# A change to a kernel

A Trainium2 kernel in raw Bass. Each change is traced through the code before it is run; then its result is given, and at the end why.

## The inputs

From the reference program:

~~~python
D_MODEL = 1024
BATCH = 1
SEQ = 512
DEPTH = 1
HEAD_DIM = 64
N_HEADS_A = 8
N_KV_A = 2
N_HEADS_B = 8
N_KV_B = 2
WIDTH_A = N_HEADS_A * HEAD_DIM
WIDTH_B = N_HEADS_B * HEAD_DIM
MIX_WIDTH = WIDTH_A + WIDTH_B
Q_BLOCK = 128
WINDOW = 128
GRID_W = 64
ROPE_THETA = 10000.0
EPS = 1e-6
D_FF = ((8 * D_MODEL + 3 * 256 - 1) // (3 * 256)) * 256
IN_COLS = (N_HEADS_A + 2 * N_KV_A + N_HEADS_B + 2 * N_KV_B) * HEAD_DIM
SPLITS = tuple(int(s) for s in np.cumsum([WIDTH_A, N_KV_A * HEAD_DIM, N_KV_A * HEAD_DIM,
                                           WIDTH_B, N_KV_B * HEAD_DIM])[:])
CHUNK = 64
MIX_WIDTH_2 = D_MODEL
ATTN_WIDTH = MIX_WIDTH_2 // 2
N_HEADS = 8
HEAD_DIM_2 = ATTN_WIDTH // N_HEADS
POOL_WIDTH = MIX_WIDTH_2 - ATTN_WIDTH
POOL_WINDOWS = (2, 4, 8, 16)
N_POOL_GROUPS = len(POOL_WINDOWS)
POOL_GROUP = POOL_WIDTH // N_POOL_GROUPS
IN_WIDTH = 3 * ATTN_WIDTH + N_HEADS + POOL_WIDTH
D_FF_2 = -(-(8 * D_MODEL) // (3 * 256)) * 256
def setup_inputs(seed=0):
    out = dict(first_inputs(seed))
    for name, value in second_inputs(seed + 1).items():
        if name != "x":
            out[name + "_2"] = value
    return out
def setup_inputs(seed=0):
    import zlib
    import numpy as np
    out = dict(_drawn_inputs(seed))
    spreads = {}
    factors = {'sink_b': 8.0}
    for name, (base, spread) in spreads.items():
        noise = np.random.default_rng([zlib.crc32(name.encode()), seed]).standard_normal(out[name].shape)
        drawn = base * np.exp(spread * noise) if base else spread * noise
        out[name] = __import__('jax').numpy.asarray(drawn.astype(out[name].dtype))
    for name, factor in factors.items():
        out[name] = (out[name] * factor).astype(out[name].dtype)
    return out
~~~

## The kernel

This version passes the check below. Parts that the changes do not touch are left out, as marked.

~~~python
from contextlib import ExitStack
import numpy as np
import concourse.bass as bass
from concourse import mybir
F32 = mybir.dt.float32
F32R = mybir.dt.float32r
BF16 = mybir.dt.bfloat16
ACT = mybir.ActivationFunctionType
ALU = mybir.AluOpType
P = 128
S = 512
D = 1024
# ... lines 13 to 18 left out
EPS = 1e-6
# ... lines 20 to 65 left out
STEPS = 4 * len(HEADS1)
# ... lines 67 to 122 left out
SUM_A = STEPS + TURN1 - 1
# ... lines 124 to 130 left out
RING_USES = [("sum", 0)]
for _t in range(TICK0, TICKS):
    RING_USES += [("middle", m) for m in MIDDLE if MIDDLE[m] == _t and m < 4]
    RING_USES += [("turn", _t - TURN1)] if 0 <= _t - TURN1 < STEPS else []
    RING_USES += [("sum", 1)] if _t == SUM_A else []
# ... lines 136 to 141 left out
def build(nc, x_in, w_in, wpool_in, cols_in, mats_in, rope_in, out):
    ctx = ExitStack()
    with ctx:
# ... lines 145 to 168 left out
        acc = place("acc", [P, S])
# ... lines 170 to 249 left out
        class Norm:
            def __init__(self, name, squared=True, added=True, summed=True):
# ... lines 252 to 255 left out
                if summed:
                    self.summed = sem(name + "_summed")
                    self.ready = sem(name + "_ready")
# ... lines 259 to 263 left out
        n_ga = Norm("n_groupA", squared=False)
        n_mp, n_fo = (Norm(n, summed=False) for n in ("n_mix", "n_down1"))
        n_in2, n_f2 = (Norm(n) for n in ("n_in2", "n_ffn2"))
        n_fin = Norm("n_final", summed=False)
# ... lines 268 to 304 left out
        class InPhase:
# ... lines 306 to 338 left out
            def low_count(self, m):
                return sum({"q": 2, "k": 2}.get(self.tiles[f][1], 1) for f in self.fins[:self.fin_count(m)])
# ... lines 341 to 365 left out
        def first_group(pe, c0, t0, h, order):
# ... lines 367 to 370 left out
            for k, j in order:
# ... lines 372 to 380 left out
                seen_j.add(j)
# ... lines 382 to 387 left out
        def sum_squares(pe, norm, n_added, source, bank, last=None):
# ... lines 389 to 393 left out
            ins.then_inc(norm.summed, 1)
        def down_last(name, half):
            return (banks[(TILE0[name] + KT - 1) % 4], banks[4])[half]
        def down_sum_begin(pe, full, half, bank):
            n = HALVES[half]
            pe.wait_ge(full.added, KT - 1)
            pe.matmul(bank[:, n], ones[:, :], acc[:, n], start=True, stop=False)
        def down_sum(pe, full, halves, half, bank):
# ... lines 402 to 405 left out
            pe.matmul(bank[:, n], ones[:, :], sw[:, (KT - 1) % 2, n], start=False, stop=True).then_inc(halves[half].summed, 1)
# ... lines 407 to 410 left out
        def pe_in(pe, ph):
# ... lines 412 to 419 left out
            for m in range(n + 4):
# ... lines 421 to 426 left out
                for what in ph.aux_at[m]:
                    kind, tile = what
                    a = ph.aux_index(what)
                    if a >= 2:
                        k2, t2 = ph.aux_order[a - 2]
                        if k2 == "sumsq":
                            pe.wait_ge(ph.norm.ready, 1)
# ... lines 434 to 438 left out
                    if kind == "sumsq":
                        pe.wait_ge(ph.norm.added, KT - 1)
                        pe.matmul(bank[:, :], ones[:, :], acc[:, :], start=True, stop=True).then_inc(ph.norm.summed, 1)
# ... lines 442 to 459 left out
        def vec_in(v, ph):
            n = len(ph.tiles)
            finished = 0
            for m in range(n + 5):
                if finished:
                    v.wait_ge(ph.fin.low, finished)
                if m < n:
# ... lines 467 to 471 left out
                    if m == 0:
                        v.wait_ge(ph.norm.ready, 1)
# ... lines 474 to 477 left out
                    v.tensor_tensor(tile_in(m)[rows, :], in_bank(ph, m)[rows, :], rstd[rows, :], ALU.mult)\
# ... lines 479 to 487 left out
                if 0 <= m - 4 < n and ph.tiles[m - 4][0] == "pool":
                    g = ph.tiles[m - 4][2]
                    v.wait_ge(ph.mix.high, g + 1)
                    v.scalar_tensor_tensor(ml[:, 4 + g, :], ph.aux_bank(("pool", m - 4))[:, :], col("pool_scale", g),
                                           mh[:, 4 + g, :].bitcast(F32), ALU.mult, ALU.subtract).then_inc(ph.mix.low, 1)
        def vec_work(v, ph, m):
            kind, what, i = ph.tiles[m]
            r = m % 2
            if kind == "pool":
# ... lines 497 to 503 left out
                while step < w:
# ... lines 505 to 507 left out
                    link(v, "v", v.tensor_tensor(o[:, step:S], src[:, step:S], src[:, 0:S - step], ALU.add))
                    src, step, turn = o, 2 * step, 1 - turn
                v.tensor_tensor(acc[:, 0:w], src[:, 0:w], cols[:, COLS["inv_count"]:COLS["inv_count"] + w], ALU.mult)\
                    .then_inc(v_link, 1)
                links["v"] += 1
                link(v, "v", v.scalar_tensor_tensor(tb[:, r, w:S], src[:, w:S], 1.0 / w, own[:, w:S], ALU.mult, ALU.subtract))
                v.tensor_tensor(tb[:, r, 0:w], acc[:, 0:w], own[:, 0:w], ALU.subtract).then_inc(ph.worked, 1)
            elif kind == "forget":
                v.wait_ge(bank_read, ph.t0 + m + 1)
                z, l, c = tile_in(m)[0:8, :], sw[0:8, r, :], tb[0:8, r, :]
                link(v, "v", v.tensor_scalar(z, z, col("b_forget", 0, slice(0, 8)), None, ALU.add))
                v.scalar_tensor_tensor(l, z, -1.0, z, ALU.mult, ALU.max).then_inc(ph.log, 1)
                v.wait_ge(ph.log, 3)
                link(v, "v", v.tensor_scalar(z, z, 0.0, None, ALU.min))
                link(v, "v", v.tensor_tensor_scan(c, z, l, 0.0, ALU.add, ALU.subtract))
                v.tensor_scalar(c, c, -1.0 / SCALE, None, ALU.mult).then_inc(ph.worked, 1)
# ... lines 524 to 604 left out
        def act_rstd(act, norm, bank, dst, count):
            act.wait_ge(norm.summed, 1)
            link(act, "a", act.activation(dst[:, :], bank[:, :], ACT.Ln, bias=col("eps"), scale=1.0 / count))
            act.activation(dst[:, :], dst[:, :], ACT.Exp, scale=-0.5).then_inc(norm.ready, 1)
# ... lines 609 to 652 left out
        def middle_bank(m):
            return ring_bank("middle", m) if m < 4 else bank1(m)
# ... lines 655 to 666 left out
        def ring_bank(what, x):
            return banks[4 + RING_USES.index((what, x)) % 2]
        def ring_free(pe, what, x):
            n = RING_USES.index((what, x))
            if n >= 2:
                last, y = RING_USES[n - 2]
                if last == "sum":
                    pe.wait_ge((n_x, n_ga)[y].ready, 1)
# ... lines 675 to 678 left out
        def pe_start(pe):
# ... lines 680 to 686 left out
            sum_squares(pe, n_x, KT, acc, ring_bank("sum", 0))
            for j in range(3):
                products(pe, bank1(j), j, [6, 7], hh, hl, 6, False, True).then_inc(used, 1)
        def pe_tick(pe, t):
# ... lines 691 to 711 left out
            if t == SUM_A:
                ring_free(pe, "sum", 1)
                sum_squares(pe, n_ga, 4, acc, ring_bank("sum", 1))
# ... lines 715 to 778 left out
        def pe_turn1(pe, n):
# ... lines 780 to 783 left out
            bank = ring_bank("turn", n)
# ... lines 785 to 801 left out
        def pe_out1(pe):
# ... lines 803 to 805 left out
            pe.wait_ge(n_ga.ready, 2)
# ... lines 807 to 814 left out
            pe.matmul(banks[6][:, :], ones[:, :], rh[:, :], start=False, stop=True).then_inc(n_gb.summed, 1)
            for d in range(3):
                out_piece(pe, d, 7).then_inc(used, 1)
            for u in range(3, len(UNITS)):
# ... lines 819 to 821 left out
                if u == 3:
                    pe.wait_ge(n_gb.ready, 1)
# ... lines 824 to 826 left out
                    if UNITS[u] == (5, 1) and k == 6:
                        half_sum(pe, 0, banks[6])
                    ins = out_piece(pe, u, k)
                ins.then_inc(first_half if half == 0 else used, 1)
        def half_sum(pe, half, bank):
            n = HALVES[half]
            pe.wait_ge(bank_read, TILE0["out1"] + UNITS.index((KT - 1, half)) + 1)
            pe.wait_ge(n_mh[half].added, 2)
            pe.matmul(bank[:, n], ones[:, :], acc[:, n], start=True, stop=False)
            pe.wait_ge(n_mh[half].squared, 3)
            pe.matmul(bank[:, n], ones[:, :], sw[:, (KT - 1) % 2, n], start=False, stop=True).then_inc(n_mh[half].summed, 1)
        def pe_halves(pe, c0, t0, h, half, order):
            n = HALVES[half]
            seen_k = -1
            for k, j in order:
                slot, bank = (c0 + j) % RING, banks[(t0 + j) % 4]
                first, last = (half, k) == (0, 0), (half, k) == (1, KT - 1)
                if first:
                    slot_wait(pe, c0 + j)
                if k > seen_k:
                    pe.wait_ge(h.low, KT * half + k + 1)
                    seen_k = k
                pe.matmul(bank[:, n], wh[:, slot, k, :], hh[:, k, n], start=first, stop=False, skip_group_check=True)
                pe.matmul(bank[:, n], wh[:, slot, k, :], hl[:, k, n], start=False, stop=False, skip_group_check=True)
                ins = pe.matmul(bank[:, n], wl[:, slot, k, :], hh[:, k, n], start=False, stop=last, skip_group_check=True)
                if last:
                    ins.then_inc(used, 1)
        def pe_gu1_first(pe):
            c0, t0 = CHUNK0["gu1"], TILE0["gu1"]
            pe.wait_ge(bank_read, t0 - 1)
            pe_halves(pe, c0, t0, h_ffn1, 0, [(k, j) for k in range(2) for j in range(2)] + [(k, 2) for k in range(2)]
                      + [(k, j) for k in (2, 3) for j in range(3)])
            half_sum(pe, 1, banks[7])
            pe_halves(pe, c0, t0, h_ffn1, 0, [(k, j) for k in (4, 5, 6) for j in range(3)] + [(k, 3) for k in range(7)]
                      + [(7, j) for j in range(4)])
            pe_halves(pe, c0, t0, h_ffn1, 1, [(k, j) for k in range(SPLIT) for j in range(4)]
                      + [(k, j) for j in range(4) for k in range(SPLIT, KT)])
        def vec_tick(v, t):
            if 0 <= t < STEPS:
                kind, qt, par, kt, vt, aux = HEADS1[t // 4]
                j, s = t % 4, t // 4
                lo, hi = key_range(kind, j)
                v.wait_ge(at1.scores, t + 1)
                if j == 0 and s >= PR1:
                    v.wait_ge(at1.turned, 4 * (s - PR1) + 4)
                v.tensor_scalar(pr1[:, s % PR1, j, lo * P:hi * P], banks[2 + t % 2][:, lo * P:hi * P], -SCALE,
                                negsink[:, aux:aux + 1] if kind == "window" else None,
                                ALU.mult, ALU.min, accum_out=negm[:, t % 8:t % 8 + 1]).then_inc(at1.maxed, 1)
            for m in V_TILES:
                if t == LOW[m, 0]:
                    vec_part1(v, m, 0)
            if 0 <= t - TURN1 < STEPS:
                n = t - TURN1
                q0, q1_ = query_range(HEADS1[n // 4][0], n % 4)
                v.wait_ge(at1.pt.high, n + 1)
                v.tensor_tensor(ptl[:, n % PT, q0 * P:q1_ * P], ring_bank("turn", n)[:, q0 * P:q1_ * P],
                                pth[:, n % PT, q0 * P:q1_ * P].bitcast(F32), ALU.subtract).then_inc(at1.pt.low, 1)
            if t % 4 == 1 and 4 < t <= STEPS + 1:
                s = t // 4 - 1
                c = slice(4 * s % 8, 4 * s % 8 + 4)
                v.wait_ge(at1.exped, 4 * s + 4)
                if s >= 2:
                    v.wait_ge(at1.normed, 4 * s - 4)
                if HEADS1[s][0] == "window":
                    v.wait_ge(at1.sinks, window_heads(s))
                    link(v, "v", v.tensor_tensor(rsum[:, c], rsum[:, c], esink[:, c], ALU.add))
                v.reciprocal(rden[:, c], rsum[:, c]).then_inc(at1.inverted, 1)
            for m in EARLY1:
                if t == DONE[m]:
                    vec_rotate(v, m)
            for m in ROPED:
                for par in range(2):
                    if t == LOW[m, par]:
                        vec_part1(v, m, par)
            for m in ROPED:
                if t == END[m] + 1:
                    vec_project1(v, m)
            for m in EARLY1:
                if t == COS[m]:
                    vec_cosine(v, m)
# ... lines 907 to 912 stand in the diff
                v.wait_ge(at1.lower, s + 1)
                v.tensor_tensor(o, banks[6 + s % 2][0:HD, :], o, ALU.add).then_inc(at1.added, 1)
            for m in range(len(IN1)):
                if t == SPLIT_LOW[m]:
                    vec_split(v, m + RING)
            for i in MIX:
                if t == MIX[i] + 1:
                    vec_mix_low(v, i)
        def window_heads(s):
            return len([h for h in HEADS1[:s + 1] if h[0] == "window"])
        def out1_of(s):
            kind, qt, par = HEADS1[s][0:3]
            return xres[HD * par:HD * par + HD, qt, :]
        def vec_project1(v, m):
            v.wait_ge(used, m + 1)
            if m == 0:
                v.wait_ge(n_x.ready, 1)
            if m in ROPED:
                dst, p = ta[:, slot1(m), :], before1(m)
                if p is not None:
                    v.wait_ge(f1.swapped[slot1(p)], 64 * (ROPED.index(p) // 2 + 1))
                    if p in EARLY1:
                        v.wait_ge(cosined0, EARLY1.index(p) + 1)
                    else:
                        v.wait_ge(f1.cosined, cosine_count(p))
                    if p in NORMED:
                        v.wait_ge(f1.squared, NORMED.index(p) + 1)
            else:
                dst = sq[:, :]
                if V_TILES.index(m):
                    v.wait_ge(f1.middle, middle_count(V_TILES[0]))
            v.tensor_tensor(dst, bank1(m)[:, :], rstd[:, :], ALU.mult).then_inc(bank_read, 1)
        def angles1(m):
            a, n = (krope, 0) if m == 0 else (rope, 0 if m in NORMED else 2)
            return a[:, n, :], a[:, n + 1, :]
        def vec_cosine(v, m):
            r = slot1(m)
            v.wait_ge(gained, 4)
            v.wait_ge(bank_read, m + 1)
            v.tensor_tensor(tb[:, r, :], ta[:, r, :], angles1(m)[0], ALU.mult).then_inc(cosined0, 1)
        def vec_rotate(v, m):
            r, n = slot1(m), EARLY1.index(m)
            v.wait_ge(f1.swapped[r], 64)
            link(v, "v", v.tensor_tensor(sw[:, r, :], sw[:, r, :], angles1(m)[1], ALU.mult))
            v.wait_ge(cosined0, n + 1)
            link(v, "v", v.tensor_tensor(tb[:, r, :], tb[:, r, :], sw[:, r, :], ALU.add))
            v.wait_ge(f1.factor, n + 1)
            v.tensor_tensor(tb[:, r, :], tb[:, r, :], hsq[:, n % 2, :], ALU.mult).then_inc(f1.early, 1)
        def vec_part1(v, m, par):
            what, i = IN1[m][1:]
            v.wait_ge(f1.part.high, PARTED.index((m, par)) + 1)
            if what == "v":
                v.tensor_tensor(v1[:, i, :, :, 1, :], middle_bank(m)[:, :].rearrange("p (b h d) -> p b h d", b=QB, h=2),
                                v1[:, i, :, :, 0, :].bitcast(F32), ALU.subtract).then_inc(f1.part.low, 1)
                return
            src = tb[:, slot1(m), :]
            _, own, other = list(pair())[par]
            if what == "q":
                q = q1[:, Q_ORDER.index(i) % 4, par, :]
                v.tensor_tensor(q[other], src[own], q[own].bitcast(F32), ALU.subtract).then_inc(f1.part.low, 1)
            else:
                v.tensor_tensor(kl1[i][own, par, :], src[own], kh1[i][own, par, :].bitcast(F32), ALU.subtract)\
                    .then_inc(f1.part.low, 1)
        def act_tick(act, t):
            for m in NORMED:
                if t == FACTOR[m]:
                    idx = NORMED.index(m)
                    act.wait_ge(f1.middle, middle_count(m))
                    act.activation(hsq[:, idx % 2, :], middle_bank(m)[:, :], ACT.Ln, bias=col("eps"))\
                        .then_inc(f1.logged, 1)
                    act.wait_ge(f1.logged, idx + 1)
                    act.activation(hsq[:, idx % 2, :], hsq[:, idx % 2, :], ACT.Exp, scale=-0.5).then_inc(f1.factor, 1)
            for m in V_TILES:
                if t == HIGH[m, 0]:
                    act_part1(act, m, 0)
            if 0 <= t - TURN1 < STEPS:
                n = t - TURN1
                q0, q1_ = query_range(HEADS1[n // 4][0], n % 4)
                act.wait_ge(at1.turned, n + 1)
                if n >= PT:
                    act.wait_ge(at1.valued, n + 1 - PT)
                act.activation(pth[:, n % PT, q0 * P:q1_ * P], ring_bank("turn", n)[:, q0 * P:q1_ * P], ACT.Copy)\
# ... lines 995 to 1030 left out
            if t == SUM_A + 1:
                act.wait_ge(n_ga.summed, 1)
                act.activation(rstd[:, :], ring_bank("sum", 1)[:, :], ACT.Ln, bias=col("eps"), scale=1.0 / 512)\
                    .then_inc(n_ga.ready, 1)
# ... lines 1035 to 1070 left out
        def gpsimd_tick(g, t):
            if t % 4 == 1 and 4 < t <= STEPS + 1:
                for n in range(t - 5, t - 1):
# ... lines 1074 to 1077 left out
                    g.tensor_scalar(p, p, rden[:, n % 8:n % 8 + 1], 1.0, ALU.mult, ALU.mult).then_inc(at1.normed, 1)
            for m in ROPED:
# ... lines 1080 to 1083 left out
                if t == COS[m]:
                    g.wait_ge(bank_read, m + 1)
                    g.wait_ge(f1.part.low, parted(before1(m)))
                    g.tensor_tensor(tb[:, r, :], ta[:, r, :], cos, ALU.mult).then_inc(f1.cosined, 1)
                if t == SIN[m]:
                    g.wait_ge(f1.swapped[r], 64 * (ROPED.index(m) // 2 + 1))
                    g.tensor_tensor(sw[:, r, :], sw[:, r, :], sin, ALU.mult).then_inc(f1.sined, 1)
                if t == ADD[m]:
                    g.wait_ge(f1.cosined, cosine_count(m))
                    g.wait_ge(f1.sined, cosine_count(m))
                    g.tensor_tensor(tb[:, r, :], tb[:, r, :], sw[:, r, :], ALU.add)\
                        .then_inc(f1.rotated if m in NORMED else f1.done, 1)
                if t == DONE[m] and m in NORMED:
# ... lines 1097 to 1099 left out
                    g.tensor_tensor(tb[:, r, :], tb[:, r, :], hsq[:, idx % 2, :], ALU.mult).then_inc(f1.done, 1)
            for i in range(7):
                if t == SQUARED[i]:
                    norm, total = (n_ga, acc) if i < 4 else (n_gb, sq)
                    o = xres[:, i, :]
                    g.wait_ge(at1.added, head_at(i, 1) + 1)
                    if i % 4 == 0:
                        g.tensor_tensor(total[:, :], o, o, ALU.mult).then_inc(norm.added, 1)
                    else:
                        if i > 1:
                            g.wait_ge(n_ga.added if i < 6 else n_gb.added, i if i < 4 else i - 1 if i == 5 else 2)
                        link(g, "g", g.tensor_tensor(rh[:, :], o, o, ALU.mult))
                        g.wait_ge(norm.added, i % 4)
                        g.tensor_tensor(total[:, :], total[:, :], rh[:, :], ALU.add).then_inc(norm.added, 1)
        def gpsimd_gains(g):
# ... lines 1115 to 1117 left out
            for a, name in enumerate(("k_norm", "k_swap")):
                g.tensor_scalar(krope[:, a, :], rope[:, a, :], col(name), 1.0, ALU.mult, ALU.mult).then_inc(gained, 1)
            for a, name in enumerate(("q_norm", "q_swap")):
                g.wait_ge(gained, a + 1)
                g.tensor_scalar(rope[:, a, :], rope[:, a, :], col(name), 1.0, ALU.mult, ALU.mult).then_inc(gained, 1)
# ... lines 1123 to 1142 left out
        def vec_mix_low(v, i):
# ... lines 1144 to 1146 left out
            v.scalar_tensor_tensor(mix_low(i), xres[:, i, :], col("group", i), mix_high(i).bitcast(F32), ALU.mult, ALU.subtract)\
                .then_inc(mixsplit1.low, 1)
        def act_tail1(act):
# ... lines 1150 to 1153 left out
            act.wait_ge(n_gb.summed, 1)
            act.activation(sq[:, :], banks[6][:, :], ACT.Ln, bias=col("eps"), scale=1.0 / 512).then_inc(ln_b, 1)
            act.wait_ge(ln_ratio, 1)
            act.activation(sq[:, :], sq[:, :], ACT.Exp, scale=-0.5).then_inc(n_gb.ready, 1)
# ... lines 1158 to 1160 left out
        EPS_SHARE = (EPS * D / P / (4 * P), EPS * EPS * D / P)
        first_half = sem("out1_first_halves")
        def vec_mix(v, u):
# ... lines 1164 to 1170 left out
            v.tensor_tensor(ta[:, d % 2, n], window[:, n], sq[:, n], ALU.mult).then_inc(mixed_parts, 1)
        def vec_mix_add(v, u):
# ... lines 1173 to 1176 left out
            v.tensor_tensor(mixed1[:, d, n], full[:, n], ta[:, d % 2, n], ALU.add).then_inc(bank_read, 1)
        def vec_half_square(v, d, half):
# ... lines 1179 to 1184 left out
            v.tensor_tensor(acc[:, n], acc[:, n], sw[:, d % 2, n], ALU.add).then_inc(norm.added, 1)
# ... lines 1186 to 1192 left out
        def vec_scale(v, jn, k, half):
            n = HALVES[half]
            v.scalar_tensor_tensor(ta[:, k % 2, n], jn.mixed[:, k, n], col(jn.post, k), rstd[:, n], ALU.mult, ALU.mult)\
                .then_inc(jn.scaled, 1)
        def vec_update(v, jn, k, half):
# ... lines 1198 to 1200 left out
            v.tensor_tensor(xres[:, k, n], xres[:, k, n], ta[:, k % 2, n], ALU.add).then_inc(jn.x_new, 1)
        def vec_half_low(v, jn, k, half):
            n = HALVES[half]
            v.wait_ge(jn.h.high, KT * half + k + 1)
            v.scalar_tensor_tensor(hl[:, k, n], xres[:, k, n], col(jn.pre, k), hh[:, k, n].bitcast(F32),
                                   ALU.mult, ALU.subtract).then_inc(jn.h.low, 1)
        def vec_h_low(v, k, h, pre):
            v.wait_ge(h.high, k + 1)
            v.scalar_tensor_tensor(hl[:, k, :], xres[:, k, :], col(pre, k), hh[:, k, :].bitcast(F32),
                                   ALU.mult, ALU.subtract).then_inc(h.low, 1)
        def vec_second_half(v, jn, ready):
            v.wait_ge(ready, 1)
# ... lines 1213 to 1221 left out
        def vec_take1(v):
            c0, g0 = CHUNK0["out1"], CHUNK0["gu1"]
            v.wait_ge(n_ga.ready, 2)
            v.wait_ge(ln_b, 1)
            v.tensor_tensor(sq[:, :], sq[:, :], rstd[:, :], ALU.subtract).then_inc(ln_ratio, 1)
            v.wait_ge(n_gb.ready, 1)
            for u in range(5):
                vec_mix(v, u)
                if u == 1:
                    v.wait_ge(n_mp.squared, 1)
                    v.tensor_tensor(acc[:, :], acc[:, :], sw[:, 0, :], ALU.add).then_inc(n_mp.added, 1)
                elif u > 1:
                    add_square(v, n_mp, u - 1, acc)
                vec_mix_add(v, u)
                vec_split(v, c0 + u + RING)
            for u in (5, 6, 7):
                vec_mix(v, u)
                if u == 5:
                    add_square(v, n_mp, 4, acc)
# ... lines 1241 to 1245 left out
            v.wait_ge(n_mh[0].ready, 1)
# ... lines 1247 to 1266 left out
            vec_second_half(v, join1, n_mh[1].ready)
        def act_h(act, k, x_new, h, pre, norm, before=0):
# ... lines 1269 to 1279 left out
        def act_half_rstd(act, norm, half, bank, eps=True):
            n = HALVES[half]
            act.wait_ge(norm.summed, 1)
# ... lines 1283 to 1286 left out
            act.activation(rstd[:, n], rstd[:, n], ACT.Exp, scale=-0.5).then_inc(norm.ready, 1)
# ... lines 1288 to 1318 left out
        def vec_sum_squares(v, jn):
            norm, s = jn.norm, jn.sqs
            v.wait_ge(norm.squared, 2 * KT)
            for k in range(0, KT, 2):
                v.tensor_tensor(s[:, k, :], s[:, k, :], s[:, k + 1, :], ALU.add).then_inc(norm.added, 1)
            for k in (0, 4):
                v.wait_ge(norm.added, k // 2 + 2)
                v.tensor_tensor(s[:, k, :], s[:, k, :], s[:, k + 2, :], ALU.add).then_inc(norm.added, 1)
            v.wait_ge(norm.added, 6)
            v.tensor_tensor(acc[:, :], s[:, 0, :], s[:, 4, :], ALU.add).then_inc(norm.added, 1)
# ... lines 1329 to 1421 left out
        def vec_attention2(v):
            for n in range(at2.n + VALUES + 3):
                if n < at2.n:
# ... lines 1425 to 1429 left out
                    v.tensor_scalar(pr2[:, s % PR2, j, lo * P:hi * P], banks[n % 3][:, lo * P:hi * P], -SCALE, None,
                                    ALU.mult, ALU.min, accum_out=negm[:, n % 8:n % 8 + 1]).then_inc(at2.maxed, 1)
# ... lines 1432 to 1481 left out
        def gpsimd_attention2(g):
            for n in range(at2.n):
# ... lines 1484 to 1486 left out
                g.tensor_scalar(p, p, rden[:, n % 8:n % 8 + 1], 1.0, ALU.mult, ALU.mult).then_inc(at2.normed, 1)
# ... lines 1488 to 1491 left out
        def add_square(eng, norm, k, dst, ring=sw):
# ... lines 1493 to 1495 left out
            else:
                eng.wait_ge(norm.added, k)
                eng.tensor_tensor(dst[:, :], dst[:, :], ring[:, k % 2, :], ALU.add).then_inc(norm.added, 1)
        def vec_down1(v):
            c0, t0, per, i0 = CHUNK0["down1"], TILE0["down1"], len(DOWN), CHUNK0["in2"]
            for d in range(KT - 1):
# ... lines 1502 to 1506 left out
                add_square(v, n_fo, d, acc)
            vec_last(v, 0)
            v.wait_ge(n_fh[0].ready, 1)
# ... lines 1510 to 1523 left out
            vec_second_half(v, join2, n_fh[1].ready)
# ... lines 1525 to 1579 left out
        def pe_gate_up(pe, gu, norm, n_added=None):
            for j in range(4):
                pe.wait_ge(low_split, gu.c0 + 4 + j + 1)
                if j == 3:
                    pe.wait_ge(norm.ready, 1)
                products(pe, banks[4 + j], (gu.c0 + j) % RING, range(KT), hh, hl, 0, True, True).then_inc(used, 1)
                if j == 0 and n_added is not None:
                    sum_squares(pe, norm, n_added, acc, banks[7])
# ... lines 1588 to 1592 left out
        def pe_gu2_first(pe):
            first_group(pe, gu2.c0, gu2.t0, h_ffn2, EARLY)
            rest_of_first_group(pe, gu2.c0, gu2.t0, 1)
            sum_squares(pe, n_f2, KT, acc, banks[7])
            for j in (2, 3):
                rest_of_first_group(pe, gu2.c0, gu2.t0, j)
        def vec_gate(v, gu, r, gate, up, i=0):
            v.wait_ge(used, gu.c0 + 4 * i + 2 * r + 1)
            v.tensor_tensor(ta[:, r, :], gate[:, :], rstd[:, :], ALU.mult).then_inc(bank_read, 1)
            v.wait_ge(used, gu.c0 + 4 * i + 2 * r + 2)
            v.tensor_tensor(sw[:, r, :], up[:, :], rstd[:, :], ALU.mult).then_inc(bank_read, 1)
        def vec_product(v, gu, r, i=0):
            v.wait_ge(gu.silu, 2 * i + r + 1)
            v.wait_ge(bank_read, gu.t0 + 4 * i + 2 * r + 2)
            v.tensor_tensor(tb[:, r, :], tb[:, r, :], sw[:, r, :], ALU.mult).then_inc(gu.product, 1)
# ... lines 1608 to 1611 left out
        def vec_gate_up(v, gu, norm):
            v.wait_ge(norm.ready, 1)
# ... lines 1614 to 1701 left out
        def vec_last_x(v, half):
# ... lines 1703 to 1707 left out
            v.tensor_tensor(xres[:, KT - 1, n], down_last("down2", half)[:, n], xres[:, KT - 1, n], ALU.add).then_inc(bank_read, 1)
        def vec_final(v, half):
            n = HALVES[half]
            v.wait_ge(n_eh[half].ready, 1)
            v.wait_ge(x_gained, KT + half)
            for k in range(KT):
                v.tensor_tensor(final[:, k, n], final[:, k, n], rstd[:, n], ALU.mult).then_inc(x_final, 1)
        def vec_down2(v):
            c0, t0, per = CHUNK0["down2"], TILE0["down2"], len(DOWN)
            for k in range(KT - 1):
# ... lines 1718 to 1721 left out
                v.tensor_tensor(xres[:, k, :], banks[(t0 + k) % 4][:, :], xres[:, k, :], ALU.add).then_inc(bank_read, 1)
                add_square(v, n_fin, k, acc)
# ... lines 1724 to 1755 left out
        def _(sp):
# ... lines 1757 to 1761 left out
            sp.dma_start(ident[:, :], mats_in[0]).then_inc(mats_loaded, 16)
            sp.dma_start(headmean[:, :], mats_in[2]).then_inc(mats_loaded, 16)
            sp.dma_start(mats_raw[:, :, :], mats_in[3:5].rearrange("m p n -> p m n")).then_inc(masks_loaded, 16)
            sp.dma_start(rope[:, :, :], rope_in).then_inc(rope_loaded, 16)
            def load(i, c, j):
                sp.wait_ge(low_split, RING * i + c + 1 - RING)
                src = w_in[c] if isinstance(i, int) else w_in[bass.ds(RING * i + c, 1), :, :, :].rearrange("o p k n -> (o p) k n")
                sp.dma_start(raw[:, j, :, :], src).then_inc(loaded[j], 16)
            for c in range(RING, 2 * RING):
                load(0, c, c % RING)
            for t in range(TICK0, TICKS):
                for m in range(len(IN1)):
                    if t == END[m] + 1 and m in ROPED and m != 1:
                        swap1(sp, m)
                    if t == SPLIT_LOW[m]:
                        load(0, m + 2 * RING, m % RING)
            sp.wait_ge(n_gb.summed, 1)
            sp.wait_ge(mixsplit1.low, 8)
            for i in range(4):
                sp.dma_start(xres[:, 2 * i:2 * i + 2, :], x_in[:, 2 * i:2 * i + 2, :]).then_inc(x_loaded[i], 16)
            over_chunks(sp, len(IN1) + 2 * RING, CHUNKS, load)
            for k in range(0, KT, 2):
                store(sp, 0, k, 2)
            store(sp, 1, 0, 2)
            store(sp, 1, 4, 2)
            store(sp, 1, 7, 1)
            sp.wait_ge(out_stored, 16 * 9)
        @block.gpsimd
        def _(g):
            gpsimd_gains(g)
            for t in range(TICK0, TICKS):
                gpsimd_tick(g, t)
            gpsimd_attention2(g)
        @block.scalar
        def _(act):
            act.preload_act_table_set("natural_log_exp_and_others")
            act.wait_ge(cols_loaded, 16)
            for k in range(KT):
                if k in (0, 2, 4):
                    act_split(act, k // 2)
                act.wait_ge(x_loaded[k // 2], 16)
                act.activation(hh[:, k, :], xres[:, k, :], ACT.Copy, scale=col("mix_pre", k)).then_inc(h_in1.high, 1)
                act_square(act, n_x, k, xres[:, k, :])
            act_constants(act)
            act_split(act, 3)
            act_rstd(act, n_x, ring_bank("sum", 0), rstd, D)
            act_split(act, RING)
            for t in range(TICK0, TICKS):
                act_tick(act, t)
            act_tail1(act)
            act_take1(act)
            for j in range(2):
                act_split(act, CHUNK0["gu1"] + RING + j)
            act_rstd(act, n_fp, banks[7], rstd, D)
            act.preload_act_table_set("silu_and_others")
            act_gate_up(act, gu1)
            act.preload_act_table_set("natural_log_exp_and_others")
            act_down1(act)
            act_in(act, in2)
            act_attention2(act)
            for k in range(KT):
                act_split(act, CHUNK0["out2"] + k + RING)
                act_h(act, k, bank_read, h_ffn2, "norm2", n_f2, TILE0["out2"])
            for j in range(2):
                act_split(act, CHUNK0["gu2"] + RING + j)
            act_rstd(act, n_f2, banks[7], rstd, D)
            act.preload_act_table_set("silu_and_others")
            act_gate_up(act, gu2)
            act.preload_act_table_set("natural_log_exp_and_others")
            act_down2(act)
        @block.vector
        def _(v):
            v.memset(cs[:, :].bitcast(F32), 0.0).then_inc(cs_zeroed, 1)
            for k in range(KT):
                if k in (0, 2, 4):
                    vec_split(v, k // 2)
                vec_h_low(v, k, h_in1, "mix_pre")
                if k >= 1:
                    add_square(v, n_x, k - 1, acc)
            add_square(v, n_x, KT - 1, acc)
# ... lines 1842 to 1849 stand in the diff
            vec_split(v, CHUNK0["gu1"] + RING)
            vec_split(v, CHUNK0["gu1"] + RING + 1)
            vec_gate_up(v, gu1, n_fp)
            vec_down1(v)
            vec_in(v, in2)
            vec_attention2(v)
            for k in range(KT):
                v.wait_ge(used, CHUNK0["out2"] + k + 1)
                v.tensor_tensor(xres[:, k, :], banks[(TILE0["out2"] + k) % 4][:, :], xres[:, k, :], ALU.add).then_inc(bank_read, 1)
                vec_split(v, CHUNK0["out2"] + k + RING)
                v.wait_ge(bank_read, TILE0["out2"] + k + 1)
                vec_h_low(v, k, h_ffn2, "norm2")
                add_square(v, n_f2, k, acc)
            for j in range(2):
                vec_split(v, CHUNK0["gu2"] + RING + j)
            vec_gate_up(v, gu2, n_f2)
            vec_down2(v)
        @block.tensor
        def _(pe):
            pe_start(pe)
            for t in range(TICK0, TICKS):
                pe_tick(pe, t)
            pe_out1(pe)
            pe_gu1_first(pe)
            pe_gate_up(pe, gu1, n_fp, 7)
            pe_down(pe, "down1", gu1, n_fo, n_fh)
            pe_in(pe, in2)
            pe_attention2(pe)
            pe_out2(pe)
            pe_gu2_first(pe)
            pe_gate_up(pe, gu2, n_f2)
            pe_down(pe, "down2", gu2, n_fin, n_eh)
            down_sum(pe, n_fin, n_eh, 1, banks[6])
def _tiles(w, columns=None):
    if columns is not None:
        w = w[:, columns]
    k, n = w.shape
    return w.reshape(k // P, P, n // P, P).transpose(2, 1, 0, 3)
def _pairs(i):
    return list(range(i * HD, i * HD + HD)) + list(range((i + 4) * HD, (i + 4) * HD + HD))
def _per_feature(v):
    return v.reshape(-1, P).T
def kernel(**inputs):
    import numpy as _np
    import concourse.bacc as _bacc
    from concourse.bass_utils import run_bass_kernel_spmd as _run
    a = {k: _np.asarray(v) for k, v in inputs.items()}
    f = _np.float32
    w1 = a["w_in"][0]
    pair_cols = [c for i in range(4) for c in _pairs(i)]
    qa, ka, va, qb, kb, vb = (w1[:, s:e] for s, e in ((0, 512), (512, 640), (640, 768), (768, 1280), (1280, 1408), (1408, 1536)))
    parts1 = {("k", 0): ka, ("k", 1): kb, ("v", 0): va, ("v", 1): vb}
    parts1.update({("q", i): qa[:, _pairs(i)] for i in range(4)})
    parts1.update({("q", 4 + i): qb[:, _pairs(i)] for i in range(4)})
    order1 = _np.concatenate([parts1[what, i] for _, what, i in IN1], axis=1)
    rows1 = pair_cols + [512 + c for c in pair_cols]
    w2 = a["w_in_2"][0]
    forget = _np.zeros((D, P), f)
    forget[:, 0:8] = w2[:, 1536:1544]
    pool_v_k = [w2[:, o + P * g:o + P * g + P] for g in range(4) for o in (1544, 1024, 512)]
    order2 = _np.concatenate(pool_v_k + [forget, w2[:, 0:512]], axis=1)
    def gate_up(gate, up):
        return _np.stack([_tiles(gate), _tiles(up)], axis=1).reshape(2 * FT, P, CH, P)
    def down(w):
        t = _np.zeros((KT, P, len(DOWN) * CH, P), f)
        t[:, :, 0:FT, :] = w.reshape(FT, P, KT, P).transpose(2, 1, 0, 3)
        return t.reshape(KT, P, len(DOWN), CH, P).transpose(0, 2, 1, 3, 4).reshape(KT * len(DOWN), P, CH, P)
    stream = _np.ascontiguousarray(_np.concatenate([
        _tiles(order1), _tiles(a["w_out"][0][rows1, :]), gate_up(a["w_gate"][0], a["w_up"][0]), down(a["w_down"][0]),
        _tiles(order2), _tiles(a["w_out_2"][0]), gate_up(a["w_gate_2"][0], a["w_up_2"][0]), down(a["w_down_2"][0])]))
    cols = _np.zeros((P, NCOLS), f)
    def put(name, v):
        cols[:v.shape[0], COLS[name]:COLS[name] + v.shape[1]] = v
    put("mix_pre", _per_feature(a["norm_mix_pre"][0]))
    put("q_norm", _np.tile(a["q_norm_a"][0], 2)[:, None])
    put("k_norm", _np.tile(a["k_norm_a"][0], 2)[:, None])
    swapped = [p ^ HALF for p in range(P)]
    put("q_swap", _np.tile(a["q_norm_a"][0], 2)[swapped][:, None])
    put("k_swap", _np.tile(a["k_norm_a"][0], 2)[swapped][:, None])
    put("sink", _np.broadcast_to(a["sink_b"][0], (P, 8)))
# ... lines 1930 to 1965 left out
~~~

## The check

Each version is built for the chip and then run in the instruction-level simulator with its race detector on. The run must end, and the outputs must be finite and agree with the reference within bounds. A version can fail by a data race, a semaphore race, a deadlock, NaN or inf, wrong values, a read of memory that it has not written, or a refusal by the build. The simulator fills memory that was never written with NaN and refuses most reads of bytes that still belong to an earlier tile.

## Change 1, to the kernel above

~~~diff
--- before.py
+++ after.py
@@ -907,6 +907,9 @@
             for m in V_TILES:
                 if t == END[m] + 1:
                     vec_project1(v, m)
+            if t == SUM_A + 1:
+                v.wait_ge(n_ga.ready, 1)
+                v.tensor_scalar(acc[:, :], ring_bank("sum", 1)[:, :], EPS_SHARE[0], EPS_SHARE[1], ALU.mult, ALU.add).then_inc(n_ga.ready, 1)
             if t > OUT_LAG and (t - OUT_LAG) % 4 == 1:
                 s = (t - OUT_LAG) // 4
                 o = out1_of(s)
@@ -1842,8 +1845,6 @@
             vec_split(v, 3)
             for t in range(TICK0, TICKS):
                 vec_tick(v, t)
-            v.wait_ge(n_ga.summed, 1)
-            v.tensor_scalar(acc[:, :], ring_bank("sum", 1)[:, :], EPS_SHARE[0], EPS_SHARE[1], ALU.mult, ALU.add).then_inc(n_ga.ready, 1)
             vec_mix_low(v, 7)
             vec_take1(v)
             vec_sum_squares(v, join1)
~~~

### Trace

1. The diff, hunk by hunk.
 - Hunk 1 adds to `vec_tick`, at `t == SUM_A + 1`, a wait `n_ga.ready >= 1`. It then adds a `tensor_scalar` from `ring_bank("sum", 1)` (PSUM bank 4 or 5) into SBUF `acc`, with `n_ga.ready` +1.
 - Hunk 2 removes, after the tick loop, the wait `n_ga.summed >= 1` and the same `tensor_scalar`. The shape stays [128, 512] fp32.

2. Does the new branch run exactly once? ACT's only printed first increment of `n_ga.ready` stands under the same `t == SUM_A + 1` over the same `range(TICK0, TICKS)`. `pe.wait_ge(n_ga.ready, 2)` could never pass in the working version if that tick were absent. It runs once.

3. Can the bank be reused while Vector reads it? `ring_free` for a use two places after a sum waits only for `ready >= 1`, which ACT alone satisfies, so a later ring use would race with Vector. `SUM_A = STEPS + TURN1 - 1`, so at that tick `_t - TURN1 = STEPS - 1` is the last turn, and ("sum", 1) is appended after it. At `SUM_A + 1` the turn index is `STEPS`, outside the range. Middles are listed only for m < 4. Could one come later? `vec_part1` and the V tiles read middles for rotation and keys that feed the scores, while scores end at `STEPS - 1`, so none is plausible after the last turn. The old code also read this bank after the whole loop. The sum is the last ring use, which closes this.

4. Do ACT and Vector collide in the bank? The Trainium skill's PSUM page calls even two readers in the same bank and quadrant a collision. ACT's Ln reads the bank and increments `n_ga.ready` on completion, and Vector now waits for that value before reading. The two reads are ordered. The removed wait on `summed` is covered: ACT itself does `act.wait_ge(n_ga.summed, 1)` before the Ln.

5. Who owns `acc` at this point?
 - GpSimd writes it for i = 0..3, giving `n_ga.added` 1, 2, 3, 4.
 - PE's `sum_squares(pe, n_ga, 4, acc, ...)` is called with count 4, and its last matmul increments `summed`. The wait inside it is in lines left out.
 - The chain is GpSimd adds, PE matmul, ACT Ln, Vector overwrite, so the PE read of `acc` precedes the overwrite.
 - For i = 4, 5, 6 the total is `sq`, not `acc`.
 - Between the new place and `vec_take1`, the printed Vector work writes `xres`, `ptl` and a mix low. `acc[:, :] + sw[:, 0, :]` comes later on Vector, after `v.wait_ge(n_ga.ready, 2)`. Its input values are unchanged.

6. Semaphore counts: ACT takes `ready` 0 to 1 and Vector takes 1 to 2. Vector's own increment follows its wait, so only ACT can meet `>= 1`. Both PE and `vec_take1` wait for 2, which needs both increments. The values are unambiguous.

7. Can Vector now block work that ACT needs before its increment? PE's sum needs four GpSimd adds. Those need `at1.added >= head_at(i, 1) + 1`, incremented by Vector at ticks `OUT_LAG + 4s + 1`, below the new lines in the same tick. If `head_at(3, 1)` were head 15, a cycle would appear.
 - GpSimd's i = 5 waits for `n_ga.added >= 4`, and i = 6 waits for `n_gb.added >= 2`; both are inside the loop. Tile 7 is absent from `range(7)` and handled in the tail.
 - So group A is finished before tiles 5, 6 and 7 are squared, several heads before the end. Its additions lie at earlier Vector ticks unless `OUT_LAG` exceeds `TURN1` by many ticks. `HEADS1` and `OUT_LAG` are left out, so the exact margin is not shown.

8. Other cycles through the omitted parts: PE's sum bank was last used by turn `STEPS - 2`, whose low part Vector issued at tick `SUM_A - 1`. The last turn's low part is at tick `SUM_A`. Both precede the new wait. ACT's lines before the Ln (995 to 1030) are left out. A wait there on Vector work of the same tick cannot be excluded, but no printed line shows one. PE work after the sum may wait for Vector, but the sum is already issued ahead of it.

9. Operand legality: one PSUM tensor input, SBUF fp32 output and two immediates, the identical instruction as before. `EPS_SHARE` is assigned in `build` before the engine blocks call `vec_tick`, so the closure finds it.

10. Neighbours on Vector: before it is `vec_project1` for V tiles, which writes `sq`; after it is the head addition on `xres` from banks 6 and 7. Neither touches `acc` or the ring bank. `vec_mix_low(v, 7)` loses nothing it shows a need for, since the new wait on `n_ga.ready` stands behind ACT's own wait on `n_ga.summed`.

11. Weighing: no fault follows from the printed lines. The riskiest access is the early overwrite of `acc`, closed by `n_ga.ready >= 1` behind ACT's `n_ga.summed` wait. The residual risk is a cycle through the omitted schedule constants. The forecast is a pass.

Verdict before the run: it passes the check (chance of passing: 88 in 100).

### Result

The version passed the check. It also gave the right result on a Trainium2 chip.

## Why change 1 passed

A near version failed with a data race:

~~~text
PsumBankConflict: PSUM bank conflict (core 0): Activation READ(bank5) and the earlier DVE READ(bank5) both use PSUM bank 5, partitions 0-31, and nothing orders them: the earlier instruction is DVE instruction #250 and engine Activation is only synchronized with DVE instructions through #247.
[cut]
~~~

From that version to this one:

~~~diff
--- before.py
+++ after.py
@@ -909,5 +909,5 @@
                     vec_project1(v, m)
             if t == SUM_A + 1:
-                v.wait_ge(n_ga.summed, 1)
+                v.wait_ge(n_ga.ready, 1)
                 v.tensor_scalar(acc[:, :], ring_bank("sum", 1)[:, :], EPS_SHARE[0], EPS_SHARE[1], ALU.mult, ALU.add).then_inc(n_ga.ready, 1)
             if t > OUT_LAG and (t - OUT_LAG) % 4 == 1:
~~~

The easiest place to break is the read of `ring_bank("sum", 1)`. PE's sum releases ACT through `act.wait_ge(n_ga.summed, 1)`, and ACT's Ln then reads that bank. The moved Vector `tensor_scalar` reads the same bank at the same tick, `t == SUM_A + 1`.

`v.wait_ge(n_ga.ready, 1)` keeps the two reads apart. The Ln carries `.then_inc(n_ga.ready, 1)`, and Vector's own increment comes after its wait, so only the Ln can satisfy it. The chain is PE sum, ACT read, Vector read and overwrite of `acc`.

The near version waited for `n_ga.summed` instead. Both readers then hung on the same PE increment, and neither waited for the other. Its message names Activation READ(bank5) against the earlier DVE READ(bank5), DVE instruction #250, with Activation synchronized only through #247. The likely pair is this `tensor_scalar` and the Ln, since the single differing line is the wait in front of that `tensor_scalar`.

The rule comes from the message and the skill's PSUM page: two engines may not access one bank and quadrant at once, reads against reads included.

The kernel before the change also waited for `n_ga.summed`, but after the whole tick loop. Later ACT-dependent waits in those ticks, such as the one on `at1.lower`, likely ordered it after the Ln; the increments of that semaphore are not printed.

The trace in hindsight. The forecast was right, and step 4 decided it: the Ln's completion increment orders the two bank reads. Step 6 supports it.

Step 5 has a false item: Vector work after the new place "writes `xres`, `ptl`". The turn index at `SUM_A + 1` is `STEPS`, outside the range, so the last `ptl` write is at tick `SUM_A`. The conclusion on `acc` stands.

Step 3 also misreads `vec_part1`: it reads `middle_bank(m)` only for V tiles and splits it into `v1`, which holds values. Its query and key branches read `tb`, so that read is not for "rotation and keys that feed the scores".

Step 3's "none is plausible" for a later middle, step 7's "several heads before the end" and step 8's ACT lines rested on left-out schedule constants or code. The pass settles the doubts about a cycle in this schedule. The correct chip run agrees with it.

To carry over. When a PSUM read on one engine is moved next to another engine's read of the same bank and quadrant, check that one of the two is ordered after the other's completion and not merely after the matmul that released both.
